# A change to a kernel

A Trainium2 kernel in raw Bass. Each change is traced through the code before it is run; then its result is given, and at the end why.

## The inputs

From the reference program:

~~~python
D_MODEL = 1024
BATCH = 1
SEQ = 512
DEPTH = 2
DEC_BATCH = 8
DEC_SEQ = 16
PAST_LEN = 256
CHUNK = 64
Q_BLOCK = 128
N_A = DEPTH // 2
N_B = DEPTH - N_A
SB_HEADS = 16
SB_HEAD_DIM = D_MODEL // SB_HEADS
SB_WIDTH = SB_HEADS * SB_HEAD_DIM
DA_HEADS = 8
DA_HEAD_DIM = D_MODEL // (2 * DA_HEADS)
DA_V_DIM = 2 * DA_HEAD_DIM
DA_WIDTH = DA_HEADS * DA_V_DIM
DA_QK_WIDTH = DA_HEADS * 2 * DA_HEAD_DIM
ROT_DIM = DA_HEAD_DIM // 4
ROPE_THETA = 500000.0
NORM_EPS = 1e-6
MASK_VALUE = -1e30
kernel_name = "yoco_stickbreak_diffattn_stream_step"
_drawn_inputs = setup_inputs
def setup_inputs(seed: int = 0) -> dict:
    key = jax.random.key(seed)
    ks = jax.random.split(key, 32)
    f32 = jnp.float32
    D = D_MODEL
    sd = D ** -0.5
    def nrm(k, shape, s=1.0):
        return jax.random.normal(k, shape, f32) * s
    def gain(k, shape):
        return 1.0 + 0.05 * jax.random.normal(k, shape, f32)
    return {
        "x_prompt": nrm(ks[0], (BATCH, SEQ, D)),
        "x_sample": nrm(ks[1], (DEC_BATCH, DEC_SEQ, D)),
        "c_prompt": nrm(ks[2], (BATCH, D)),
        "c_sample": nrm(ks[3], (DEC_BATCH, D)),
        "cache_a_k": nrm(ks[4], (N_A, DEC_BATCH, PAST_LEN, SB_HEADS, SB_HEAD_DIM)),
        "cache_a_v": nrm(ks[5], (N_A, DEC_BATCH, PAST_LEN, SB_HEADS, SB_HEAD_DIM)),
        "cache_b_k": nrm(ks[6], (DEC_BATCH, PAST_LEN, DA_HEADS, 2, DA_HEAD_DIM)),
        "cache_b_v": nrm(ks[7], (DEC_BATCH, PAST_LEN, DA_HEADS, DA_V_DIM)),
        "ln_pre_a": gain(ks[8], (N_A, D)),
        "ln_post_a": gain(ks[9], (N_A, D)),
        "mod_w_a": nrm(ks[10], (N_A, D, 3 * D), sd),
        "mod_b_a": nrm(ks[11], (N_A, 3 * D), 0.02),
        "w_in_a": nrm(ks[12], (N_A, D, 4 * SB_WIDTH), sd),
        "w_out_a": nrm(ks[13], (N_A, SB_WIDTH, D), SB_WIDTH ** -0.5),
        "ln_kv": gain(ks[14], (D,)),
        "mod_w_kv": nrm(ks[15], (D, 2 * D), sd),
        "mod_b_kv": nrm(ks[16], (2 * D,), 0.02),
        "w_kv_b": nrm(ks[17], (D, DA_QK_WIDTH + DA_WIDTH), sd),
        "ln_pre_b": gain(ks[18], (N_B, D)),
        "ln_post_b": gain(ks[19], (N_B, D)),
        "mod_w_b": nrm(ks[20], (N_B, D, 3 * D), sd),
        "mod_b_b": nrm(ks[21], (N_B, 3 * D), 0.02),
        "w_in_b": nrm(ks[22], (N_B, D, DA_QK_WIDTH + DA_WIDTH), sd),
        "w_out_b": nrm(ks[23], (N_B, DA_WIDTH, D), DA_WIDTH ** -0.5),
        "lambda_q1": nrm(ks[24], (N_B, DA_HEAD_DIM), 0.1),
        "lambda_k1": nrm(ks[25], (N_B, DA_HEAD_DIM), 0.1),
        "lambda_q2": nrm(ks[26], (N_B, DA_HEAD_DIM), 0.1),
        "lambda_k2": nrm(ks[27], (N_B, DA_HEAD_DIM), 0.1),
        "subln_b": gain(ks[28], (N_B, DA_V_DIM)),
    }
def setup_inputs(seed=0):
    import zlib
    import numpy as np
    out = dict(_drawn_inputs(seed))
    spreads = {}
    factors = {'mod_b_kv': 2.701, 'lambda_q1': 5.746, 'lambda_k1': 8.0}
    for name, (base, spread) in spreads.items():
        noise = np.random.default_rng([zlib.crc32(name.encode()), seed]).standard_normal(out[name].shape)
        drawn = base * np.exp(spread * noise) if base else spread * noise
        out[name] = __import__('jax').numpy.asarray(drawn.astype(out[name].dtype))
    for name, factor in factors.items():
        out[name] = (out[name] * factor).astype(out[name].dtype)
    return out
~~~

## The kernel

This version passes the check below. Parts that the changes do not touch are left out, as marked.

~~~python
import math
from contextlib import ExitStack
import numpy as np
import concourse.bass as bass
from concourse import mybir
from concourse.alu_op_type import AluOpType as ALU
F32 = mybir.dt.float32
BF16 = mybir.dt.bfloat16
F32R = mybir.dt.float32r
ACT = mybir.ActivationFunctionType
AX = mybir.AxisListType
P = 128
D = 1024
KT = D // P
SEQ = 512
NT = SEQ // P
NSEQ = 8
NEW = 16
TT = NT + 1
TOK = TT * P
PAST = 256
PK = PAST // P
KEYS = PAST + NEW
PAIRS = 8
HD = 64
CHUNK = 64
NC = 512
ROWS = 1 + NSEQ
SCALE = HD ** -0.5
EPS = 1e-6
NEG = -1e30
# ... lines 32 to 34 left out
HEAD = 8
UNITS = [(h, i) for i in (3, 2, 1, 0) for h in (0, 1)]
# ... lines 37 to 41 left out
def constant_table():
# ... lines 43 to 50 left out
    for s in range(NSEQ):
        t[p % 32 == 1 + s, C_EXS + NEW * s:C_EXS + NEW * (s + 1)] = 1.0
    inv = np.float32(500000.0) ** (-np.arange(0, ROT, 2, dtype=np.float32) / np.float32(ROT))
    for i in range(TT):
        pos = (P * i + p) if i < NT else PAST + p % NEW
        ang = pos.astype(np.float32)[:, None] * inv[None, :].astype(np.float32)
        t[:, C_COS + HALF * i:C_COS + HALF * (i + 1)] = np.cos(ang)
        t[:, C_SIN + HALF * i:C_SIN + HALF * (i + 1)] = np.sin(ang)
    comp = (p // NEW) % 2
    t[:, C_M0] = comp == 0
    t[:, C_M1] = comp == 1
    for g in range(2):
        t[p, C_PAIR + P * g + NEW * (4 * g + p // 32) + p % NEW] = 1.0
# ... lines 64 to 72 stand in the diff
        def sb(name, shape, dt=F32):
            return ctx.enter_context(nc.sbuf_tensor(name, shape, dt))
        def sem(name):
            return ctx.enter_context(nc.semaphore(name))
        with nc.sbuf_tensor("arena_rounded", [P, 40 * KB], F32R) as rounded:
            pass
        arena = sb("arena", [P, 141 * KB])
# ... lines 80 to 84 left out
        X, RA, RB, RC, RD, KN = (region(20) for _ in range(6))
        X_r, RA_r = (rounded[:, 20 * KB * n:20 * KB * (n + 1)] for n in range(2))
        WR, RH = region(16), region(5)
# ... lines 88 to 91 left out
        def sub(r, a, n):
            return r[:, int(a * KB):int(a * KB) + n]
        def cut(r, a, /, **dims):
            names = " ".join(dims)
            return sub(r, a, math.prod(dims.values())).rearrange(f"p ({names}) -> p {names}", **dims)
        hhl = sb("h_parts", [P, 2, KT, TOK], F32R)
        whl = sb("w_parts", [P, 2, 2, 2 * NC], F32R)
        hhi, hlo = hhl[:, 0], hhl[:, 1]
        x = tok(X)
        wraw = [sub(WR, 4 * b, 2 * NC) for b in range(2)]
        G = [sb(f"gate_{l}", [P, 2, D]) for l in "ab"]
# ... lines 103 to 112 stand in the diff
        rstd = sb("rstd", [P, 2 * TT])
        small = sb("small", [P, 64])
        ysq = sb("ysq", [P, 2, TT])
        yvar = sb("yvar", [P, 3, TT])
        neglam = sb("neglam", [P, 1])
        sgn = sb("sgn", [P, 1])
        epsilon = sb("epsilon", [P, 1])
        osum = sb("osum", [P, TT * PAIRS])
        subs = sb("subs", [P, 1])
        PIECES = [(0, 1), (1, 2), (2, 4), (4, 6), (6, 8)]
        NF = len(PIECES)
        X_ORDER = [NT] + list(range(NT))
        first = [cut(r, a, k=KT, n=2 * P * (k1 - k0)) for (r, a), (k0, k1) in
                 zip(((RA, 0), (RA, 8), (RC, 0), (RD, 0), (RA, 0)), PIECES)]
# ... lines 127 to 133 left out
        kT, qT, v, knat, qnat = feat(RA), feat(RB), tok(RC), tok(RD), tok(KN)
# ... lines 135 to 140 left out
        beta, stay, ex = cut(X, 0, b=4, n=NC), cut(X, 8, b=4, n=NC), cut(X, 16, b=2, n=NC)
# ... lines 142 to 147 left out
        ktc = [cut(X, 8.5 * b, k=PAIRS, n=KEYS) for b in range(2)]
        qb = cut(X, 17, k=PAIRS, n=32)
        so = cut(RC, 10, b=2, n=2 * P)
        gsig = sub(RH, 0, TOK)
        sbeta, sstay, sex = (cut(RC, 2.25 * b, g=2, n=KEYS) for b in range(3))
# ... lines 153 to 156 left out
        ktcb = [cut(KN, 8.5 * b, k=PAIRS, n=KEYS) for b in range(2)]
        qbb = cut(KN, 17, k=PAIRS, n=32)
# ... lines 159 to 163 left out
        ps = [ctx.enter_context(nc.psum_tensor(f"bank{b}", [P, NC], F32)) for b in range(8)]
# ... lines 165 to 195 left out
        SL = 4
        A0, YA, B0, YB = 0, 6, 8, 14
# ... lines 198 to 219 left out
        tasks, task_end = [], []
# ... lines 221 to 246 left out
        def msum_low(ci):
            return (sub(X_r, 18, NC), sub(RA_r, 18, NC))[ci]
        def msum_high(ci):
            return (sub(X_r, 16, NC), sub(RA_r, 16, NC))[ci]
        spread = sub(RA_r, 14, 2 * P)
        def batch_buffer(m):
            return mraw[0] if m % 2 == 0 else mraw[1] if m < 12 else mraw[2]
# ... lines 254 to 259 stand in the diff
        s_w, s_mw = [sem(f"weights_in{b}") for b in range(2)], [sem(f"mod_weights_in{b}") for b in range(2)]
        s_whi_k, s_wlo_k = sem("w_high_one_k"), sem("w_low_one_k")
        s_whi, s_wlo, s_wu = sem("w_high"), sem("w_low"), sem("w_slot_used")
        s_mu, s_macc, s_msum, s_mout, s_mdone = (sem(n) for n in (
            "mod_slot_used", "mod_first_summed", "mod_partial_read", "mod_out", "mod_read"))
        s_dve = sem("dve_chain")
        s_ss, s_sqrt, s_rstd, s_xh0, s_xh = (sem(n) for n in (
            "squares_summed", "sqrt_done", "rstd_ready", "normed_first", "normed_dve"))
        NORM_DVE = [NT] + list(range(NT))
        s_tr, s_trA, s_trV = sem("transposed"), sem("transposed_read_act"), sem("transposed_read_dve")
        s_pj, s_pjA, s_pjV = sem("projected"), sem("projected_read_act"), sem("projected_read_dve")
        s_hhi, s_hlo, s_hhs, s_hls = sem("h_high"), sem("h_low"), sem("h_high_samples"), sem("h_low_samples")
        s_stored = {n: sem("stored_" + n) for n in ("ak", "av", "bk", "bv")}
        s_rot = sem("rotated")
        s_yv, s_ysr, s_yr, s_x2, s_xr, s_xs = (sem(n) for n in (
            "y_variance", "y_sqrt", "y_rstd", "x_updated", "x_back", "x_spilled"))
        s_ekv, s_ehi, s_elo, s_hb = (sem(n) for n in ("entry_modulated", "entry_high", "entry_low", "h_b_modulated"))
        s_gact, s_gate = sem("gate_silu"), sem("gated")
        s_zero = sem("zeroed")
        a_gs, a_gg, s_gs = sem("a_gate_sigmoid"), sem("a_gate_silu"), sem("samples_gated")
        s_gw = [[sem(f"g_weights_in{l}{b}") for b in range(2)] for l in "ab"]
        s_ghi, s_glo, s_g, s_gr = ([sem(f"g_{n}_{l}") for l in "ab"] for n in ("w_high", "w_low", "projected", "read"))
        a_z, a_sig, a_ex, a_mul, a_t, a_at, a_av, a_or = (sem("a_" + n) for n in (
            "z_ready", "sigmoids", "scanned", "a_ready", "t_ready", "at_ready", "o_ready", "o_read"))
        c_kt, c_krA, c_krV, c_q, c_z, c_sig, c_ex, c_mul, c_t, c_at, c_av, c_or, c_ot, c_od = (sem("c_" + n) for n in (
            "k_transposed", "k_read_act", "k_read_dve", "q_staged", "z_ready", "sigmoids", "scanned",
            "a_ready", "t_ready", "at_ready", "o_ready", "o_read", "o_transposed", "o_done"))
        c_k, c_v, c_vn = ([sem(f"c_{n}_in{b}") for b in range(2)] for n in ("k", "v", "vnew"))
        b_s, b_mx, b_nb, b_p, b_rc, b_c1, b_w, b_t, b_wt, b_o, b_or = (sem("b_" + n) for n in (
            "s_ready", "max", "neg_max", "p_ready", "reciprocal", "coefficient", "w_ready", "t_ready",
            "wt_ready", "o_ready", "o_read"))
        (d_kt, d_krA, d_krV, d_q, d_s, d_mx, d_nb, d_p, d_rc, d_rs, d_cm, d_wt, d_wtr, d_o, d_or) = (
            sem("d_" + n) for n in ("k_transposed", "k_read_act", "k_read_dve", "q_staged", "s_ready",
                                    "max", "neg_max", "p_ready", "reciprocal", "row_scale", "combiner", "wt_ready",
                                    "wt_read", "o_ready", "o_read"))
        d_k, d_v, d_vn, d_out = ([sem(f"d_{n}{b}") for b in range(2)] for n in ("k_in", "v_in", "vnew_in", "o_out"))
        s_osq, s_oss, s_ov, s_osr, s_og, s_oin, s_out = (sem(n) for n in (
# ... lines 297 to 330 left out
        tr_of, uses = {}, []
        for st, groups, banks in STAGES:
# ... lines 333 to 342 left out
        def wait_group_read(eng, st, grp):
            wait_tr_read(eng, next(n for n, g in tr_of[st] if g == grp))
        def wait_stage_read(eng, st):
# ... lines 346 to 407 left out
        def _(sp):
# ... lines 409 to 423 left out
            def load_batch(m):
# ... lines 425 to 429 left out
                if m == 13:
                    sp.wait_ge(s_mdone, task_end[NF + 1])
# ... lines 432 to 443 left out
            load(1)
            load_first(3)
            load(2)
# ... lines 447 to 453 stand in the diff
            load(3)
            load_batch(1)
            sp.wait_ge(s_xh0, TT)
            for l, (bias, ln) in enumerate(((i["mod_b_a"], i["ln_post_a"]), (i["mod_b_b"], i["ln_post_b"]))):
                sp.dma_start(gvec[l][0], bias[0, 2 * D:3 * D].partition_broadcast(P)).then_inc(s_gb, 16)
                sp.dma_start(gvec[l][1], ln[0].partition_broadcast(P)).then_inc(s_gb, 16)
# ... lines 460 to 465 stand in the diff
                    load_batch(2 * e + 1)
            def gates(l, slots, between):
                def one(p):
# ... lines 469 to 478 left out
            def load_k(s, b):
                for k in range(PK):
                    sp.dma_start(kc[b][:, k], caches["ak"][s, :, k]).then_inc(c_k[b], 16)
# ... lines 482 to 496 stand in the diff
            gates(0, SL * YA, early_a)
            sp.wait_ge(s_glo[0], HEAD + PAIRS)
            load(SL * YA)
# ... lines 500 to 506 stand in the diff
            with sp.Fori(1, NSEQ // 2 - 1) as it:
                for b in range(2):
                    next_k(it * 2 + (b + 1), 1 - b)
                    load_v(it * 2 + b, b)
            next_k(NSEQ - 1, 1)
            load_v(NSEQ - 2, 0)
            load_v(NSEQ - 1, 1)
            sp.wait_ge(c_z, HEAD + 2 * NSEQ)
# ... lines 515 to 529 left out
            def load_vb(s, b):
# ... lines 531 to 533 left out
                sp.dma_start(vnewb[b][0:NEW], bv_rows[s].rearrange("q (c n) -> q c n", c=2)).then_inc(d_vn[b], 16)
            def early_b(p):
                if p == 2:
                    sp.dma_start(kcb[1], caches["bk"][1]).then_inc(d_k[1], 16)
                elif p == 6:
                    sp.wait_ge(s_stored["bv"], 32)
# ... lines 540 to 560 left out
            sp.wait_ge(s_tr, tr_of["og"][-1][0] + 1)
# ... lines 562 to 568 left out
            sp.wait_ge(s_stored["bk"], 32)
        @block.gpsimd
        def _(pool):
# ... lines 572 to 578 left out
            def store(name, src, ci):
                wait_chunk_read(pool, ci)
                pool.dma_start(out_p[name], src[:, 0:NT, :]).then_inc(s_stored[name], 16)
                pool.dma_start(out_s[name], src[:, NT, :]).then_inc(s_stored[name], 16)
# ... lines 583 to 599 left out
            pool.wait_ge(s_tr, tr_of["q2b"][-1][0] + 1)
            pool.wait_ge(s_stored["bk"], 32)
# ... lines 602 to 606 left out
            def rows_out(s):
                q = s // 2 % 2
                pool.wait_ge(d_or, s + (HEAD + 2))
                for j in range(4):
                    heads = slice(2 * P * j, 2 * P * (j + 1))
                    pool.dma_start(o_rows[s:s + 2, :, heads].rearrange("s q n -> q s n"),
                                 osb[32 * j:32 * j + NEW, 2 * q:2 * q + 2]).then_inc(d_out[q], 16)
# ... lines 614 to 619 left out
        def _(act):
# ... lines 621 to 667 left out
            def entry_copy(idx):
                n, grp = tr_of["xb"][idx]
                act.wait_ge(s_tr, n + 1)
# ... lines 671 to 730 left out
            def read_group(stage, idx, dst):
                n, grp = tr_of[stage][idx]
                if "act" in uses[n][0]:
                    act.wait_ge(s_tr, n + 1)
# ... lines 735 to 976 left out
        def _(dve):
            chain = [0]
            def link(ins):
                chain[0] += 1
                ins.then_inc(s_dve, 1)
                dve.wait_ge(s_dve, chain[0])
# ... lines 983 to 1009 left out
            def finish_task(n):
# ... lines 1011 to 1035 left out
                else:
# ... lines 1037 to 1041 left out
                    nc.vector.tensor_tensor(dst, dst, gvec[layer][1][:, half], ALU.mult).then_inc(s_mdone, 1)
# ... lines 1043 to 1059 left out
            def y_bias(layer):
                ci = (YA, YB)[layer]
                dve.wait_ge(s_pjA, freed[ci, tiles(ci)[-1]][0][1])
                nc.vector.tensor_scalar(yvar[:, 1, :], ysq[:, 0, :], EPS, None, ALU.add).then_inc(s_yv, 1)
            def y_gated(ci, t):
# ... lines 1065 to 1067 left out
                nc.vector.tensor_tensor(ysb[:, t, NC * c:NC * (c + 1)], ps[t][:, :], gate, ALU.mult).then_inc(s_pjV, 1)
            def y_end(layer, pos):
# ... lines 1070 to 1077 left out
                nc.vector.scalar_tensor_tensor(x[:, t, :], ysb[:, t, :], yvar[:, 0, t:t + 1], x[:, t, :],
                                               ALU.mult, ALU.add).then_inc(s_x2, 1)
# ... lines 1080 to 1147 left out
            def b_mods(s):
                if s % 2 == 0:
                    samples_mod(hb32, hb32, s // 2, 4).then_inc(s_hb, 1)
                for k in (2 * s, 2 * s + 1):
                    prompt_mod(hb32, hb32, k, slice(0, SEQ), 4).then_inc(s_hb, 1)
# ... lines 1153 to 1170 left out
            def read_group(stage, idx, dst):
                n, grp = tr_of[stage][idx]
                if "dve" in uses[n][0]:
                    dve.wait_ge(s_tr, n + 1)
# ... lines 1175 to 1219 left out
            def samples_a(q):
                n = next(n for n, grp in tr_of["xa"] if grp == ("q", q))
                dve.wait_ge(s_mdone, q + 1)
                dve.wait_ge(s_tr, n + 1)
# ... lines 1224 to 1247 left out
            dve.wait_ge(s_mask, 16)
            nc.vector.tensor_copy(spread, const[:, C_EXP:C_EXP + 2 * P]).then_inc(s_spread, 1)
            nc.vector.tensor_copy(maskb[:, :], maskf).then_inc(s_maskb, 1)
            dve.wait_ge(s_lam_in, 32)
            link(nc.vector.tensor_tensor(lamv[:, 0:3:2, :], lamv[:, 0:3:2, :], lamv[:, 1:4:2, :], ALU.mult))
            nc.vector.tensor_reduce(small[:, 0:2], lamv[:, 0:3:2, :], AX.X, ALU.add).then_inc(s_lam, 1)
# ... lines 1254 to 1258 left out
            def rotate(a, tmp, c0, c1, t0=0, t1=TT):
# ... lines 1260 to 1266 left out
                nc.vector.tensor_tensor(tm[0], x1, cs, ALU.mult)
                nc.vector.tensor_tensor(tm[1], x2, sn, ALU.mult)
                link(nc.vector.tensor_tensor(tm[2], x1, sn, ALU.mult))
                link(nc.vector.tensor_tensor(x1, tm[0], tm[1], ALU.subtract))
                link(nc.vector.tensor_tensor(tm[0], x2, cs, ALU.mult))
                nc.vector.tensor_tensor(x2, tm[2], tm[0], ALU.add).then_inc(s_rot, 1)
            stream(A0, YA, SL, gates=0)
            dve.wait_ge(s_stored["ak"], 32)
            def scan(p, u):
# ... lines 1276 to 1289 stand in the diff
                    scan(p, u + 4)
                    mul(p, u + 4)
                    if u == 0 and p:
                        read_v(p - 1)
# ... lines 1294 to 1304 left out
            def gate_silu(p):
                dve.wait_ge(a_gs, HEAD + p + 1)
                nc.vector.tensor_tensor(gT[0][:, p, :], gT[0][:, p, :], gsig, ALU.mult).then_inc(a_gg, 1)
            def gate_prompt(p):
                dve.wait_ge(a_gg, HEAD + p + 1)
                dve.wait_ge(a_or, HEAD + p + 1)
                nc.vector.tensor_tensor(qT[:, p, 0:SEQ], qT[:, p, 0:SEQ], gT[0][:, p, 0:SEQ], ALU.mult).then_inc(s_gate, 1)
# ... lines 1312 to 1317 stand in the diff
                    mul(0, u)
            for p in range(PAIRS):
                pair_a(p, p % 2, p + 1 < PAIRS)
            dve.wait_ge(a_t, HEAD + 8 * PAIRS)
            def read_k(ktcs, bank, ready, done, s):
                for c in (1, 3):
                    dve.wait_ge(ready, HEAD + 4 * s + c + 1)
                    nc.vector.tensor_copy(ktcs[s % 2][:, 2 * c:2 * c + 2, 0:PAST],
                                          bank(("k", s, c))[:, :].rearrange("p (a n) -> p a n", a=2)).then_inc(done, 1)
            def scans_s(s):
# ... lines 1328 to 1340 stand in the diff
                    part = (slice(None), slice(4 * j, 4 * j + 4), slice(SEQ, TOK))
                    nc.vector.tensor_tensor(hlo[part], src[part], hhi[part].bitcast(F32), ALU.subtract).then_inc(s_hls, 1)
            def take_o(s):
                dve.wait_ge(c_ot, s + (HEAD + 1))
                for h in range(2):
                    rows = slice(HD * h, HD * (h + 1))
                    own = bank_a(("o", s, 0))[rows, 0:2 * P].rearrange("p (a n) -> p a n", a=PAIRS)[:, :, NEW * h:NEW * (h + 1)]
                    ins = nc.vector.tensor_copy(qT[rows, :, bass.ds(s * NEW + SEQ, NEW)], own)
                ins.then_inc(c_od, 1)
            for s in range(NSEQ):
# ... lines 1351 to 1356 stand in the diff
                    gate_silu(PAIRS - 1)
                if s == 2:
                    gate_prompt(PAIRS - 1)
# ... lines 1360 to 1370 left out
            for j in range(2):
                part = (slice(None), slice(4 * j, 4 * j + 4), slice(SEQ, TOK))
                nc.vector.tensor_tensor(qT[part], qT[part], gT[0][part], ALU.mult).then_inc(s_gs, 1)
# ... lines 1374 to 1383 left out
            dve.wait_ge(s_stored["bk"], 32)
            def maxes(p, u):
# ... lines 1386 to 1393 left out
                nc.vector.tensor_scalar(nb, mx, -SCALE, None, ALU.mult).then_inc(b_nb, 1)
            def combine(p, u):
# ... lines 1396 to 1401 left out
                nc.vector.scalar_tensor_tensor(small[:, c1:c1 + 1], small[:, l:l + 1], small[:, r + 1:r + 2], neglam[:, :],
                                               ALU.mult, ALU.mult).then_inc(b_c1, 1)
                dve.wait_ge(b_c1, p * NT + (HEAD + u + 1))
                nc.vector.scalar_tensor_tensor(pr[:, u % 2, 0, 0:w], pr[:, u % 2, 1, 0:w], small[:, c1:c1 + 1],
                                               pr[:, u % 2, 0, 0:w], ALU.mult, ALU.add).then_inc(b_w, 1)
# ... lines 1407 to 1428 left out
            def soft_s(s, tile=None):
                for g in range(2):
                    dve.wait_ge(d_s, s * 2 + (HEAD + g + 1))
                    nc.vector.tensor_reduce(small[:, 16 + g:17 + g], ps[2 + g][:, 0:KEYS], AX.X, ALU.max).then_inc(d_mx, 1)
# ... lines 1433 to 1437 left out
                for g in range(2):
                    dve.wait_ge(d_p, s * 2 + (HEAD + g + 1))
# ... lines 1440 to 1444 left out
                    nc.vector.tensor_scalar(cmat[:, g, :], const[:, C_PAIR + P * g:C_PAIR + P * (g + 1)],
                                            small[:, 24 + g:25 + g], None, ALU.mult).then_inc(d_cm, 1)
            def head_sums(t):
                dve.wait_ge(s_osq, t + (HEAD + 1))
                out = osum[:, bass.ts(t, PAIRS)]
                nc.vector.tensor_reduce(out, osq.rearrange("p c (h e) -> p c h e", e=P), AX.X, ALU.add).then_inc(s_oss, 1)
            def head_variance(c0, c1):
                dve.wait_ge(s_oss, HEAD + c1)
                c = slice(PAIRS * c0, PAIRS * c1)
                nc.vector.tensor_scalar(osum[:, c], osum[:, c], 1.0 / P, EPS, ALU.mult, ALU.add).then_inc(s_ov, 1)
# ... lines 1455 to 1458 left out
            def head_norm(t, a=0, b=2):
# ... lines 1460 to 1462 left out
                nc.vector.tensor_tensor(o3, o3, rms, ALU.mult).then_inc(s_og, b - a)
            def gate_groups(groups):
                for n, grp in groups:
                    dve.wait_ge(s_tr, n + 1)
                    dve.wait_ge(s_gact, KT if grp[0] == "s" else grp[1] + 1)
                    nc.vector.scalar_tensor_tensor(tr_dst(gT[1], grp), tr_bank(n, grp), subs[:, 0:1], tr_dst(gT[1], grp),
                                                   ALU.mult, ALU.mult).then_inc(s_trV, 1)
# ... lines 1470 to 1509 left out
        def _(pe):
            for s in (a_z, a_t, a_av, c_kt, c_z, c_t, c_av, c_ot, b_s, b_t, b_o, d_kt, d_s, d_wt, d_o, *s_g):
                pe.sem_inc(s, HEAD)
            mm, tp = nc.tensor.matmul, nc.tensor.transpose
# ... lines 1514 to 1521 left out
            def second(n):
                pos, r = tasks[n]
                pe.wait_ge(s_msum, sum_of(pos) + 1)
                if n:
                    pe.wait_ge(s_mdone, n)
# ... lines 1527 to 1529 left out
                if pos < NF:
                    for f in range(2 * (PIECES[pos][1] - PIECES[pos][0])):
                        last = mm(bank[:, ROWS * f:ROWS * (f + 1)], m[:, P * f:P * (f + 1)],
                                  const[:, C_SEL:C_SEL + ROWS], start=True, stop=True)
                elif c < 4:
                    for f in range(4):
                        last = mm(bank[:, 2 * ROWS * f:2 * ROWS * (f + 1)], m[:, P * f:P * (f + 1)],
                                  const[:, C_SE2:C_SE2 + 2 * ROWS], start=True, stop=True)
                else:
                    r0 = HD * ((pos - NF) % 2)
                    rows = slice(r0, r0 + HD)
                    for a, part in enumerate((msum_high, msum_low)):
                        last = mm(bank[:, :], spread[rows, P * r:P * (r + 1)], part((pos - NF) // 2)[rows],
                                  start=a == 0, stop=a == 1)
                last.then_inc(s_mout, 1)
            def first_mod(n):
                pe.wait_ge(s_first[n], 32)
                if n:
                    pe.wait_ge(s_mdone, n)
                for kk in range(2):
                    for j in range(4):
                        last = mm(ps[5][32 * j:32 * j + 32, 0:first[n].shape[2]], cT[:, 4 * kk + j, :], first[n][:, 4 * kk + j, :],
                                  start=kk == 0, stop=kk == 1)
                last.then_inc(s_macc, 1)
            def side_mods(m):
                ci, s = divmod(m, SL)
                if s == 0:
                    pe.wait_ge(s_msum, NF + ci)
                    pe.wait_ge(s_mdone, NF)
                pe.wait_ge(s_mw[m % 2], 16 * (m // 2 + 1))
                for b in range(2):
                    for kk in range(2):
                        j = 2 * b + kk
                        last = mm(ps[5][32 * j:32 * j + 32, :], cT[:, 2 * s + kk, :], batch_buffer(m)[:, kk, NC * b:NC * (b + 1)],
                                  start=s == 0, stop=s == SL - 1, skip_group_check=True)
                last.then_inc(s_mu, 1)
            def turn(stage, idx):
# ... lines 1567 to 1573 left out
                for b in range(PIECES[k][1] - PIECES[k][0] if kind == "q" else 4):
# ... lines 1575 to 1586 left out
                    last = tp(ps[uses[n][1]][:, P * b:P * (b + 1)], src[:, t, P * f:P * (f + 1)], ident)
                last.then_inc(s_tr, 1)
            tr_src = {"xa": xh, "qa": qnat, "ka": knat, "xb": xh2, "kb": kbn, "q1b": qbn, "q2b": qbn, "og": obuf}
            natural_ready = {"qa": lambda: wait_chunk_read(pe, A0 + 1), "ka": lambda: wait_chunk_read(pe, A0 + 3),
                             "kb": lambda: pe.wait_ge(s_rot, 1), "q1b": lambda: pe.wait_ge(s_rot, 2)}
            def project(ci, name):
# ... lines 1593 to 1614 left out
                for step, (k, t) in enumerate(steps):
# ... lines 1616 to 1648 left out
                    if chunks[ci][0] == "aq" and t < NT:
                        wf = [part[:, P * t:P * (t + 1)] for part in w]
                        last = parts(ps[t][:, :], wf, (hhi[:, k, 0:SEQ], hlo[:, k, 0:SEQ]), k == 0, k == KT - 1)
                    else:
                        last = parts(ps[t][:, :], (hhi[:, k, tt], hlo[:, k, tt]), w, k == 0, k == KT - 1)
                    if k == KT - 1:
                        last.then_inc(s_pj, 1)
                    if step < ends[k]:
                        continue
                    if kk and s < SL - 1:
                        last.then_inc(s_wu, 1)
# ... lines 1660 to 1679 left out
            def gate(l, p, b, n):
# ... lines 1681 to 1686 left out
                for k in (2 * kq, 2 * kq + 1):
                    tt = slice(320 * half, 320 * (half + 1))
                    last = parts(ps[7][:, 0:320], (w[0][:, k, :], w[1][:, k, :]), (hhi[:, k, tt], hlo[:, k, tt]),
                                 k == 0, k == KT - 1)
                if kq == 3:
                    last.then_inc(s_g[l], 1)
            def scores_a(p, two):
                for u in (2 * two, 2 * two + 1):
# ... lines 1695 to 1704 stand in the diff
                pe.wait_ge(a_mul, p * 8 + (HEAD + u + 1))
                pe.wait_ge(a_at, p * 8 + (HEAD + u - 1))
                for j in range(q + 1):
                    last = tp(ps[4 + u % 2][:, P * j:P * (j + 1)], beta[:, u % 4, P * j:P * (j + 1)], ident)
                last.then_inc(a_t, 1)
            def values_a(p):
                pe.wait_ge(a_at, p * 8 + (HEAD + 8))
                pe.wait_ge(a_or, p + HEAD)
                for j in range(NT):
                    for h in range(2):
                        last = mm(ps[6][HD * h:HD * (h + 1), P * j:SEQ], v[:, j, P * p + HD * h:P * p + HD * (h + 1)],
                                  AT[:, h, j, P * j:SEQ], start=j == 0, stop=True, skip_group_check=True)
                last.then_inc(a_av, 1)
# ... lines 1718 to 1728 left out
            wait_stage_read(pe, "qa")
            wait_stage_read(pe, "ka")
            for two in range(2):
                wait_read(pe, YA - 1, 2 * two)
                wait_read(pe, YA - 1, 2 * two + 1)
                scores_a(0, two)
            pe.wait_ge(s_mdone, len(tasks))
# ... lines 1736 to 1738 left out
            def turn_k(kcs, order_of, bank, done, k_in, pieces, ready, s, gates_read=None):
                pe.wait_ge(k_in[s % 2], 16 * pieces * (s // 2 + 1))
                for c in range(4):
# ... lines 1742 to 1746 left out
                    for a in range(2):
                        j = 2 * c + a
                        for k in range(PK):
                            last = tp(bank(("k", s, c))[:, PAST * a + P * k:PAST * a + P * (k + 1)],
                                      kcs[s % 2][:, k, j // 4, P * (j % 4):P * (j % 4 + 1)], ident)
                    last.then_inc(ready, 1)
            def read_a(kind, s, c):
                if kind == "o":
                    pe.wait_ge(c_od, HEAD + s + 1)
                else:
# ... lines 1757 to 1763 stand in the diff
                for g in range(2):
                    pe.wait_ge(free, s * 2 + (HEAD + g - 1))
# ... lines 1766 to 1777 stand in the diff
                for g in range(2):
                    last = tp(bank_a(("o", s, 0))[:, P * g:P * (g + 1)], so[:, b, P * g:P * (g + 1)], ident)
                last.then_inc(c_ot, 1)
            def sample_a(s, b, more, first=False):
                if more:
                    turn_k(kc, turned, bank_a, read_a, c_k, PK, c_kt, s + 1)
                if not first:
                    turn_o(s - 1, 1 - b)
                for g in range(2):
                    pe.wait_ge(c_mul, s * 2 + (HEAD + g + 1))
                    pe.wait_ge(c_at, s * 2 + (HEAD + g - 1))
                    for k in range(3):
                        w = P if k < 2 else NEW
# ... lines 1791 to 1797 stand in the diff
                for k in range(3):
                    w = P if k < 2 else NEW
                    for g in range(2):
                        if k == 0:
                            pe.wait_ge(c_at, s * 2 + (HEAD + g + 1))
                        for j in range(4):
                            pair = slice(P * (4 * g + j), P * (4 * g + j + 1))
                            v_ = vc[b][:, k, g, P * j:P * (j + 1)] if k < 2 else vnew[b][0:NEW, pair]
                            last = mm(ps[6][32 * j:32 * j + 32, P * g:P * (g + 1)], sAT[0:w, g, k, 32 * j:32 * j + 32], v_,
                                      start=k == 0 and g == 0, stop=k == 2, skip_group_check=True)
# ... lines 1808 to 1814 stand in the diff
            pe.wait_ge(c_at, HEAD + 2 * NSEQ)
            pe.wait_ge(c_krA, HEAD + 2 * NSEQ)
            pe.wait_ge(c_krV, HEAD + 2 * NSEQ)
            for ci in range(YA, B0):
# ... lines 1819 to 1821 left out
            def scores_b(p, u):
# ... lines 1823 to 1825 left out
                for half in range(2):
                    n = w - CHUNK * (1 - half)
                    for c in range(2):
                        rows = slice(HD * c, HD * (c + 1))
                        last = mm(ps[2 * (u % 2) + c][CHUNK * half:CHUNK * (half + 1), SEQ - w:SEQ - w + n],
                                  qbT[rows, p, P * q + CHUNK * half:P * q + CHUNK * (half + 1)], kbT[rows, p, 0:n],
                                  start=True, stop=True, skip_group_check=True)
                last.then_inc(b_s, 1)
            def turn_b(p, u):
                pe.wait_ge(b_w, p * NT + (HEAD + u + 1))
                pe.wait_ge(b_wt, p * NT + (HEAD + u - 1))
                for j in range(NT - u):
                    last = tp(ps[4 + u % 2][:, P * j:P * (j + 1)], pr[:, u % 2, 0, P * j:P * (j + 1)], ident)
                last.then_inc(b_t, 1)
            def values_b(p, u):
                pe.wait_ge(b_wt, p * NT + (HEAD + u + 1))
                pe.wait_ge(b_or, p * NT + (HEAD + u))
                for j in range(NT - u):
                    last = mm(ps[6][:, 0:P], wT[:, u % 2, P * j:P * (j + 1)], vb[:, j, P * p:P * (p + 1)],
                              start=j == 0, stop=j == NT - 1 - u)
                last.then_inc(b_o, 1)
# ... lines 1847 to 1886 left out
            def sample_b(s, b, more):
# ... lines 1888 to 1891 left out
                for k in range(3):
                    w = P if k < 2 else NEW
                    for g in range(2):
                        last = mm(ps[4][0:w, P * k:P * (k + 1)], spr[:, g, P * k:P * k + w], cmat[:, g, :],
# ... lines 1896 to 1902 stand in the diff
                pe.wait_ge(d_v[b], (s - b) * 16 + 32)
                pe.wait_ge(d_vn[b], (s - b) * 8 + 16)
                pe.wait_ge(d_wtr, s + (HEAD + 1))
                pe.wait_ge(d_or, s + HEAD)
                for k in range(3):
                    w = P if k < 2 else NEW
                    for g in range(2):
                        for j in range(4):
                            hh = 4 * g + j
                            v_ = vcb[b][:, k, g, P * j:P * (j + 1)] if k < 2 else vnewb[b][0:NEW, g, P * j:P * (j + 1)]
                            last = mm(ps[5][32 * j:32 * j + 32, P * g:P * (g + 1)], swT[0:w, k, NEW * hh:NEW * hh + 32], v_,
# ... lines 1914 to 1920 stand in the diff
            for idx in (2, 3):
                turn("og", idx)
            for ci in range(YB, len(chunks)):
                project(ci, "yb")
_OUTS = [("y_p", (1, SEQ, D)), ("y_s", (NSEQ, NEW, D)), ("ak_p", (1, 1, SEQ, 16, HD)), ("av_p", (1, 1, SEQ, 16, HD)),
         ("bk_p", (1, SEQ, 8, 2, HD)), ("bv_p", (1, SEQ, 8, P)), ("ak_s", (1, NSEQ, NEW, 16, HD)),
         ("av_s", (1, NSEQ, NEW, 16, HD)), ("bk_s", (NSEQ, NEW, 8, 2, HD)), ("bv_s", (NSEQ, NEW, 8, P))]
def kernel(**inputs):
    import concourse.bacc as _bacc
    from concourse.bass_utils import run_bass_kernel_spmd as _run
    a = {k: np.ascontiguousarray(x) for k, x in inputs.items()}
    def columns(rows):
        return np.ascontiguousarray(rows.reshape(-1, KT, P).transpose(2, 0, 1))
# ... lines 1934 to 1944 left out
    ins = {n: nc.dram_tensor(f"in_{n}", x.shape, F32, kind="ExternalInput").ap() for n, x in arrays.items()}
    outs = {n: nc.dram_tensor(f"out_{n}", shape, F32, kind="ExternalOutput").ap() for n, shape in _OUTS}
    ins["x_scratch"] = nc.dram_tensor("x_scratch", (P, TT, D), F32, kind="Internal").ap()
    ins["o_scratch"] = nc.dram_tensor("o_scratch", (NSEQ, NEW, 2, 4, P), F32, kind="Internal").ap()
# ... lines 1949 to 1951 left out
~~~

## The check

Each version is built for the chip and then run in the instruction-level simulator with its race detector on. The run must end, and the outputs must be finite and agree with the reference within bounds. A version can fail by a data race, a semaphore race, a deadlock, NaN or inf, wrong values, a read of memory that it has not written, or a refusal by the build. The simulator fills memory that was never written with NaN and refuses most reads of bytes that still belong to an earlier tile. The race detector takes semaphore waits and drains, with what follows from them, as order. Queue order serves between TensorE's matmuls and transposes, except in the row-tile case below; on another engine it does not order a compute instruction's write after an earlier compute instruction's read, whatever the distance. It also counts as data races, when nothing orders them, two engines on one PSUM bank and 32-partition quadrant, reads included; two matmuls from different row tiles of one tiling mode into one bank and quadrant; and two Pool instructions in which different Q7 cores both read or both write the same 16 partitions, the cores being counted from each operand's start partition. A wait on an engine's compute instruction covers its earlier compute instructions. Most reads of SBUF or PSUM bytes last written under another tensor's name are refused, padding included.

## Change 1, to the kernel above

~~~diff
--- before.py
+++ after.py
@@ -64,9 +64,9 @@
     return t
 def mask_table():
     q, k = np.arange(P)[:, None], np.arange(P)[None, :]
-    return np.concatenate([
-        np.where(k < q, 0.0, NEG), np.where(k // HD <= q // HD, 0.0, NEG),
-        np.where(np.arange(NEW)[None, :] < q % NEW, 0.0, NEG), np.eye(P)], axis=1).astype(np.float32)
+    last = np.arange(SEQ)[None, :] == SEQ - P + q - 1
+    last_new = np.arange(KEYS)[None, :] == PAST + q % NEW - 1
+    return np.concatenate([last, last_new, np.where(k // HD <= q // HD, 0.0, NEG), np.eye(P)], axis=1).astype(np.float32)
 def build(nc, i, o):
     ctx = ExitStack()
     with ctx:
@@ -103,10 +103,10 @@
         modT = sb("modT", [P, 6, KT, ROWS])
         const = sb("const", [P, C_N])
         ident = const[:, C_ID:C_ID + P]
-        maskf = cut(RD, 16, n=3 * P + NEW)
-        maskb = sb("maskb", [P, 2 * P + NEW + P], BF16)
-        mask_sb, mask_da = maskb[:, 0:P], maskb[:, P:2 * P]
-        mask_new, identb = maskb[:, 2 * P:2 * P + NEW], maskb[:, 2 * P + NEW:]
+        maskf = cut(RD, 16, n=2 * P)
+        maskb = sb("maskb", [P, 2 * P], BF16)
+        mask_da, identb = maskb[:, 0:P], maskb[:, P:2 * P]
+        opens_p, opens_s = sub(KN, 16, SEQ), sub(RH, 3, KEYS)
         lnT = sb("lnT", [P, 3, KT])
         biasT = sb("biasT", [P, 6, KT])
         ss = sb("ss", [P, 2 * TT])
@@ -254,6 +254,7 @@
         s_const, s_mask, s_c, s_vec, s_lam_in = (sem(n) for n in ("const_in", "mask_in", "c_in", "vectors_in", "lambda_in"))
         s_x = [sem(f"x_in{t}") for t in range(TT)]
         s_spread = sem("spread_rounded")
+        s_opens = [sem(f"scan_opens_in{n}") for n in range(2)]
         s_maskb, s_silu_c, s_cz, s_lam, s_lamx = (sem(n) for n in (
             "masks_cast", "silu_c", "c_zeroed", "lambda_dots", "lambda_exp"))
         s_gb, s_first = sem("gate_vectors_in"), [sem(f"first_in{n}") for n in range(NF)]
@@ -447,7 +448,7 @@
             sp.wait_ge(s_macc, 2)
             load_first(4)
             sp.dma_start(const[:, C_EXP:C_N], i["consts"][:, C_EXP:C_N]).then_inc(s_const, 16)
-            sp.dma_start(maskf, i["masks"]).then_inc(s_mask, 16)
+            sp.dma_start(maskf, i["masks"][:, SEQ + KEYS:]).then_inc(s_mask, 16)
             sp.dma_start(lamv, i["lam"].partition_broadcast(P)).then_inc(s_lam_in, 16)
             sp.dma_start(subs[:, :], i["subln_b"].rearrange("a (n b) -> (a n) b", b=1)).then_inc(s_lam_in, 16)
             load_batch(0)
@@ -460,6 +461,9 @@
             for n in range(2, SL * YA):
                 if n + 2 < SL * YA:
                     load(n + 2)
+                if n == SL * (A0 + 4):
+                    sp.wait_ge(s_tr, tr_of["qa"][-1][0] + 1)
+                    sp.dma_start(opens_p, i["masks"][:, 0:SEQ]).then_inc(s_opens[0], 16)
                 if n - 1 in event_slots and n - 1 != event_slots[-1]:
                     e = event_slots.index(n - 1) + 1
                     load_batch(2 * e)
@@ -482,15 +486,19 @@
             def next_k(s, b):
                 sp.wait_ge(c_kt, s * 4 + (HEAD - 4))
                 load_k(s, b)
-            def load_v(s, b):
+            def load_v(s, b, first=False):
                 sp.wait_ge(c_av, s + (HEAD - 1))
                 for k in range(PK):
                     sp.dma_start(vc[b][:, k], caches["av"][s, :, k]).then_inc(c_v[b], 16)
+                if first:
+                    sp.wait_ge(a_ex, HEAD + 8 * PAIRS)
                 sp.dma_start(vnew[b][0:NEW, :], av_rows[s]).then_inc(c_vn[b], 16)
             def early_a(p):
                 if p == 2:
                     sp.wait_ge(s_mu, BATCHES)
                     load_k(0, 0)
+                    sp.wait_ge(s_mdone, len(tasks))
+                    sp.dma_start(opens_s, i["masks"][:, SEQ:SEQ + KEYS]).then_inc(s_opens[1], 16)
                 elif p == 6:
                     sp.wait_ge(a_z, HEAD + 8 * 4)
                     load_k(1, 1)
@@ -500,7 +508,7 @@
             load(SL * YA + 1)
             sp.wait_ge(s_stored["av"], 32)
             sp.wait_ge(a_z, HEAD + 8 * PAIRS)
-            load_v(0, 0)
+            load_v(0, 0, first=True)
             sp.wait_ge(a_av, HEAD + PAIRS)
             load_v(1, 1)
             next_k(2, 0)
@@ -1276,14 +1284,15 @@
                 w = P * (UNITS[u][1] + 1)
                 dve.wait_ge(a_sig, p * 8 + (HEAD + u + 1))
                 dve.wait_ge(a_mul, p * 8 + (HEAD + u - 1))
-                st = stay[:, u % 4, w - 1:0:-1]
-                nc.vector.tensor_tensor_scan(ex[:, u % 2, 0:w - 1][:, ::-1], st, st, 1.0, ALU.mult, ALU.bypass)\
+                here = slice(SEQ - w, SEQ - 1)
+                nc.vector.tensor_tensor_scan(ex[:, u % 2, here][:, ::-1], stay[:, u % 4, w - 1:0:-1], opens_p[:, here][:, ::-1],
+                                             0.0, ALU.mult, ALU.add)\
                     .then_inc(a_ex, 1)
             def mul(p, u):
                 w = P * (UNITS[u][1] + 1)
                 dve.wait_ge(a_ex, p * 8 + (HEAD + u + 1))
-                b = beta[:, u % 4, 0:w - 1]
-                nc.vector.tensor_tensor(b, b, ex[:, u % 2, 0:w - 1], ALU.mult).then_inc(a_mul, 1)
+                b = beta[:, u % 4, 0:w]
+                nc.vector.tensor_tensor(b, b, ex[:, u % 2, SEQ - w:SEQ], ALU.mult).then_inc(a_mul, 1)
             def pair_a(p, b, more):
                 mul(p, 3)
                 for u in range(4):
@@ -1312,6 +1321,9 @@
             def read_v(p):
                 dve.wait_ge(a_av, p + (HEAD + 1))
                 nc.vector.tensor_copy(qT[:, p, 0:SEQ], ps[6][:, :]).then_inc(a_or, 1)
+            dve.wait_ge(s_opens[0], 16)
+            dve.wait_ge(a_sig, HEAD + 1)
+            link(nc.vector.memset(ex[:, :, SEQ - 1:SEQ], 0.0))
             for u in range(4):
                 scan(0, u)
                 if u < 3:
@@ -1328,13 +1340,12 @@
                 for g in range(2):
                     dve.wait_ge(c_sig, s * 2 + (HEAD + g + 1))
                     dve.wait_ge(c_mul, s * 2 + (HEAD + g - 1))
-                    st = sstay[:, g, KEYS - 1:0:-1]
-                    nc.vector.tensor_tensor_scan(sex[:, g, 0:KEYS - 1][:, ::-1], st, st, 1.0, ALU.mult, ALU.bypass)\
-                        .then_inc(c_ex, 1)
+                    nc.vector.tensor_tensor_scan(sex[:, g, 0:KEYS - 1][:, ::-1], sstay[:, g, KEYS - 1:0:-1],
+                                                 opens_s[:, 0:KEYS - 1][:, ::-1], 0.0, ALU.mult, ALU.add).then_inc(c_ex, 1)
                 for g in range(2):
                     dve.wait_ge(c_ex, s * 2 + (HEAD + g + 1))
-                    bt = sbeta[:, g, 0:KEYS - 1]
-                    nc.vector.tensor_tensor(bt, bt, sex[:, g, 0:KEYS - 1], ALU.mult).then_inc(c_mul, 1)
+                    bt = sbeta[:, g, :]
+                    nc.vector.tensor_tensor(bt, bt, sex[:, g, :], ALU.mult).then_inc(c_mul, 1)
             def sample_low(src, n):
                 for j in range(2):
                     dve.wait_ge(s_hhs, 2 * n + j + 1)
@@ -1351,6 +1362,9 @@
                 read_k(ktc, bank_a, c_kt, c_krV, s)
                 if s == 0:
                     read_v(PAIRS - 1)
+                    dve.wait_ge(s_opens[1], 16)
+                    dve.wait_ge(s_stored["av"], 32)
+                    link(nc.vector.memset(sex[:, :, KEYS - 1:KEYS], 0.0))
                 if s > 1:
                     take_o(s - 2)
                 if s == 1:
@@ -1695,10 +1709,7 @@
                     h, q = UNITS[u]
                     rows, w = slice(HD * h, HD * (h + 1)), P * (q + 1)
                     pe.wait_ge(a_sig, p * 8 + (HEAD + u - 3))
-                    mm(ps[u % 4][:, 0:w], qT[rows, p, P * q:P * (q + 1)], kT[rows, p, 0:w], start=True, stop=True)
-                for u in (2 * two, 2 * two + 1):
-                    q = UNITS[u][1]
-                    mm(ps[u % 4][:, P * q:P * (q + 1)], identb, mask_sb, start=False, stop=True, skip_group_check=True)\
+                    mm(ps[u % 4][:, 0:w], qT[rows, p, P * q:P * (q + 1)], kT[rows, p, 0:w], start=True, stop=True)\
                         .then_inc(a_z, 1)
             def turn_a(p, u):
                 h, q = UNITS[u]
@@ -1757,7 +1768,7 @@
                     pe.wait_ge((c_krA, c_krV)[c % 2], HEAD + 2 * s + c // 2 + 1)
             def read_b(kind, s, c):
                 pe.wait_ge((d_krA, d_krV)[c % 2], HEAD + 2 * s + c // 2 + 1)
-            def scores_s(s, ktcs, b, q, k_read, staged, ready, free, add_mask):
+            def scores_s(s, ktcs, b, q, k_read, staged, ready, free):
                 for k_r in k_read:
                     pe.wait_ge(k_r, s * 2 + (HEAD + 2))
                 pe.wait_ge(staged, s * 3 + (HEAD + 3))
@@ -1766,12 +1777,7 @@
                     for j in range(4):
                         last = mm(ps[2 + g][32 * j:32 * j + 32, 0:KEYS], q[:, 4 * g + j, :], ktcs[b][:, 4 * g + j, :],
                                   start=True, stop=True, skip_group_check=True)
-                    if not add_mask:
-                        last.then_inc(ready, 1)
-                if add_mask:
-                    for g in range(2):
-                        mm(ps[2 + g][:, PAST:KEYS], identb, mask_new, start=False, stop=True, skip_group_check=True)\
-                            .then_inc(ready, 1)
+                    last.then_inc(ready, 1)
             def turn_o(s, b):
                 pe.wait_ge(c_or, s + (HEAD + 1))
                 read_a(*(turned[-2] if s == NSEQ - 1 else turned[turned.index(("o", s, 0)) - 3]))
@@ -1791,7 +1797,7 @@
                         last = tp(ps[4 + g][0:w, P * k:P * (k + 1)], sbeta[:, g, P * k:P * k + w], ident)
                     last.then_inc(c_t, 1)
                 if more:
-                    scores_s(s + 1, ktc, 1 - b, qb, (c_krA, c_krV), c_q, c_z, c_sig, True)
+                    scores_s(s + 1, ktc, 1 - b, qb, (c_krA, c_krV), c_q, c_z, c_sig)
                 pe.wait_ge(c_v[b], (s - b) * 16 + 32)
                 pe.wait_ge(c_vn[b], (s - b) * 8 + 16)
                 pe.wait_ge(c_or, s + HEAD)
@@ -1808,7 +1814,7 @@
                 last.then_inc(c_av, 1)
             turn_k(kc, turned, bank_a, read_a, c_k, PK, c_kt, 0, gates_read=s_gr[0])
             values_a(PAIRS - 1)
-            scores_s(0, ktc, 0, qb, (c_krA, c_krV), c_q, c_z, c_sig, True)
+            scores_s(0, ktc, 0, qb, (c_krA, c_krV), c_q, c_z, c_sig)
             pe.wait_ge(a_or, HEAD + PAIRS)
             for s in range(NSEQ):
                 sample_a(s, s % 2, s + 1 < NSEQ, first=s == 0)
@@ -1896,7 +1902,7 @@
                                   start=g == 0, stop=g == 1)
                 last.then_inc(d_wt, 1)
                 if more:
-                    scores_s(s + 1, ktcb, 1 - b, qbb, (d_krA, d_krV), d_q, d_s, d_p, False)
+                    scores_s(s + 1, ktcb, 1 - b, qbb, (d_krA, d_krV), d_q, d_s, d_p)
                 if not more:
                     turn("og", 0)
                     turn("og", 1)
@@ -1914,7 +1920,7 @@
                                       start=k == 0 and g == 0, stop=k == 2, skip_group_check=True)
                 last.then_inc(d_o, 1)
             pe.wait_ge(s_zero, 3)
-            scores_s(0, ktcb, 0, qbb, (d_krA, d_krV), d_q, d_s, d_p, False)
+            scores_s(0, ktcb, 0, qbb, (d_krA, d_krV), d_q, d_s, d_p)
             for s in range(NSEQ):
                 sample_b(s, s % 2, s + 1 < NSEQ)
             pe.wait_ge(d_or, HEAD + NSEQ)
~~~

### Trace

1. Hunks, in order.
 - `mask_table`: the two additive strict masks become one-hot "opens" tables; row width is 512+272+128+128 = 1040.
 - Tiles: `maskf` and `maskb` shrink to 2P; `opens_p` is in KN at 16, `opens_s` in RH at 3.
 - Semaphores: `s_opens[0]` and `s_opens[1]` are added.
 - SP: `maskf` is loaded from a slice; `opens_p` is loaded at slot 16, `opens_s` at gate p == 2; `load_v(0, 0, first=True)` has a new wait.
 - DVE: both scans take mult/add from 0, `ex` is aligned right, both multiplies run to full width, and last columns are memset.
 - PE: mask matmuls are removed from `scores_a` and `scores_s`, and increments move to the score matmuls.

2. Prompt arithmetic. For tile i, w = 128(i+1), and `here = slice(SEQ - w, SEQ - 1)` puts key k at column 512-w+k. The scan gives ex[k] = ex[k+1]*stay[k+1] + open[k], starting from 0.
 - Row q opens at column 383+q, which is key w-128+q-1, the last key with k < q in the diagonal tile. There ex = 0*stay+1 = 1; one key lower it is stay[last]; above it, 0.
 - Row q = 0 with w = 128: column 383 is below `here` (384..510), so the row is all zero, which is right for no keys. With w = 512, column 383 is key 383, the last of the preceding tile. Right.
 - Lengths: `stay[:, u % 4, w - 1:0:-1]` has w-1 items, as has `here`: 511 for u=0, 127 for u=7.
 - Without the mask the sigmoids in masked columns stay finite, and ex = 0 removes them. The product over allowed keys is unchanged.

3. Sample arithmetic. `PAST + q % NEW - 1` gives 255 for new row 0 and 270 for row 15, matching the removed `< q % NEW`. Output 0..270, `sstay` 271..1 and `opens_s[:, 0:KEYS - 1]` each have 271 items. The multiply uses all 272, the last being the memset zero. Right.

4. Is column 511 of `ex` always written before `mul` reads it? `link(nc.vector.memset(ex[:, :, SEQ - 1:SEQ], 0.0))` runs before `scan(0, u)`, and `link` waits for its completion. Scans write at most column 510, so the zero lasts. For u=7, `mul` reads 384..511: 384..510 come from the scan and 511 from the memset. Closed. The tile is in X at 16..20, and the wait `a_sig, HEAD + 1` comes before the memset, the same first-sigmoid gate that the earlier scan of `ex` buffer 0 used. Buffer 1 is now first written one sigmoid earlier than before. ACT's waits ahead of its first sigmoid are left out, so that x tile 4 is entirely free by then is not shown here.

5. Scan reuse. Unit u writes `ex[:, u % 2]` after `a_mul >= p*8+HEAD+u-1`, which means the multiply of u-2 has completed. For p=0, u=2 that is HEAD+1, unit 0. For p=7, u=7 it is HEAD+62, pair 7's unit 5. With right alignment the short units still overlap the long ones, and the same wait covers every column.

6. Does right alignment reach a new neighbour? KB is 256 elements, since `region(20)` holds 5*1024. `ex` buffer 0 is X elements 4096..4607 and `qb` is 4352..4607. Unit 6 formerly read 4096..4222 and now reads 4480..4607, inside `qb`. So staging of `qb` must follow the last even multiply. PE transposes unit 7 only after `a_mul`, and DVE waits `a_t, HEAD + 8 * PAIRS` before writing `ktc`. The staging of `qb` is left out, so which of these it waits on is not shown. Sharing X with `beta` makes a whole-phase wait likely, but it stays open.

7. `opens_p` in KN, elements 4096..4607. `qnat` is `tok(KN)`, so this is its sample tile. SP waits `s_tr >= tr_of["qa"][-1][0] + 1`, so the last q transpose has read it, and PE had itself waited for the chunk that wrote it. DVE waits `s_opens[0], 16` before its first scan. Before the tile is reused, `load_v(0, 0, first=True)` waits `a_ex, HEAD + 8 * PAIRS` ahead of the `vnew` DMA. Each scan signals `a_ex` on completion and 64 scans bring that total, so a `vnew[0]` placed there cannot overwrite a read. Two other occupants, `ktcb` (0..17) and `qbb` (17..18), belong to block B.

8. Can the SP wait at n = 16 deadlock? `load(18)` is issued before it, so slots 0..18 are loaded or queued. The qa source needs only chunk A0+1 (slots up to 7): `wait_chunk_read(pe, A0 + 1)`. The turn point inside `project` is left out. A turn before slot 16 cannot depend on this wait; one placed after slot 18 would close a cycle. Nothing printed puts it there.

9. `opens_s` in RH. `gsig` is elements 0..639 and `opens_s` 768..1039 of 1280, so they are disjoint. The DMA follows `s_mdone, len(tasks)`, so modulation readers of RH are finished. That wait depends on PE and DVE tasks, and PE itself waits for it just after `scores_a(0, two)`, before the pairs; no task shown needs gate weights p >= 2, so no cycle appears. DVE waits `s_opens[1], 16` at s == 0. Other late RH users are left out.

10. `sex` column 271. `sex` is in RC elements 1152..1695, over `v`. Before the memset, DVE does `read_v(PAIRS - 1)`, which waits `a_av` (PE has finished with v), and waits `s_stored["av"], 32` (both store DMAs have read v). `link` orders memset to multiply. `scans_s` writes only 0..270, so the zero serves all eight samples. Closed.

11. PE. `scores_a` gives one `a_z` increment per unit as before, so 64 in all. Units u and u+1 use banks 0 and 1, so ACT reading u's bank does not meet the next matmul. K=64 row tiles: unit 0 (rows 0..63) writes bank 0 and unit 1 (rows 64..127) bank 1. Bank u%4 sees one h, since u and u+4 share it, and `a_sig` stands between. The score matmuls have `start=True, stop=True`, so dropping the accumulating mask matmul leaves no unfinished group. `scores_s` raises `ready` once per g; each printed call drops the ninth argument.

12. Operands. The scan inputs are two float32 SBUF tensors on all 128 partitions, so they start in one quadrant and fit the two-SBUF-input rule for VectorE in the Trainium skill. `maskf` is [P, 256], equal to the `i["masks"][:, SEQ + KEYS:]` width and to `maskb`. `mask_da` is 0..127 and `identb` 128..255, matching the table order. `mask_sb` and `mask_new` have no printed use left.

13. Weighing. Values, counts and printed waits close. The riskiest new access is the `opens_p` DMA into KN, closed by the `s_tr` wait before it and by `sp.wait_ge(a_ex, HEAD + 8 * PAIRS)` after it. What stays open is in lines left out, among it `qb` staging against unit 6's multiply and late users of RH. A race would come first if one of these failed. The forecast is a pass.

Verdict before the run: it passes the check (chance of passing: 79 in 100).

### Result

The version passed the check.

## Why change 1 passed

A near version failed with a data race:

~~~text
RaceCondition: Single-core race (core 0)
WRITE(arena) without proper synchronization with prior op READ(arena) that updates stored_av to 16, but this WRITE only waited on stored_av >= 0. The prior op is SDMA packets on SWDGE queue 0 (qPoolDynamic) engines 0,1,2,3,4,5,6,7,8,9,10,11,12,13,14,15 (#2 on engine 0).
Prior Instruction I-484 :  PL DMACopy wait:S[projected_read_act]>=18 out=[dt.float32@out_av_p_set:[[1024, 128], [131072, 4], [1, 1024]]] in=[dt.float32@arena_set+15360:[[36096, 128], [1024, 4], [1, 1024]]] queue=qPoolDynamic mode=Copy oob_is_err=True cce_op=AluOpType.bypass single_packet=False ant_dge_precooked=False  update:S[stored_av]+=16
[cut]
~~~

From that version to this one:

~~~diff
--- before.py
+++ after.py
@@ -1364,4 +1364,5 @@
                     read_v(PAIRS - 1)
                     dve.wait_ge(s_opens[1], 16)
+                    dve.wait_ge(s_stored["av"], 32)
                     link(nc.vector.memset(sex[:, :, KEYS - 1:KEYS], 0.0))
                 if s > 1:
~~~

Most exposed is the DVE memset of the last column of each `sex` buffer. `sex` starts at RC element 1152, arena element 16512, so the memset writes 16783 and 17055. Both lie in token tile 1 of `v` (16384 to 17407), which I-484 stores: its read starts at arena element 15360 and covers four tiles of 1024.

DVE's other waits order different work. `read_v(PAIRS - 1)` waits `a_av`, so PE has read `v`, but not the store DMA. `s_opens[1]` comes from an SP DMA issued inside `early_a`, before SP's own `sp.wait_ge(s_stored["av"], 32)`. The scans write `sex` only after `c_sig`; the new memset runs ahead of that.

`dve.wait_ge(s_stored["av"], 32)` covers both stores of 16. The near version lacks only this line, and its message says the write waited for `stored_av >= 0`; it does not name the writing instruction, likely this memset. The message's complaint decides: a write by an engine other than the DMA's issuer needs a wait, or what follows from waits and drains, that covers the DMA's earlier read. The Trainium skill's DMA page agrees that data has landed only at the full increment. On a chip, a late store would send a zero to `av_p`; not run.

The trace in hindsight. The forecast was right. Step 10 decided it: it placed `sex` at RC 1152..1695 over `v` and closed both readers, PE through `a_av` and the two stores through `s_stored["av"], 32`. Step 13 ranked `opens_p` as riskiest; the near run broke at step 10's place instead. No step's conclusion is false; step 11's "banks 0 and 1" holds only for the first two of every four units, since the bank is `u % 4` and the next two use banks 2 and 3.

Left-out lines carried four doubts: whether x tile 4 is free (step 4), `qb` staging against unit 6 at 4480..4607 (step 6), the turn point in `project` (step 8) and late RH users (step 9). The pass settles them for the simulator only. Step 7's `vnew[0]` placement was also conditional.

To carry over. When a new memset moves the first write of a reused buffer ahead of the wait that used to gate it, list every earlier reader of those bytes, store DMAs included, and find a wait on the writing engine that covers each.
